# A change to a kernel

A Trainium2 kernel in raw Bass. Each change is traced through the code before it is run; then its result is given, and at the end why.

## The inputs

From the reference program:

~~~python
D_MODEL = 1024
BATCH = 1
SEQ = 256
DEPTH = 1
HEAD_DIM = 64
N_Q_HEADS = D_MODEL // HEAD_DIM
N_KV_HEADS = N_Q_HEADS // 4
Q_PER_KV = N_Q_HEADS // N_KV_HEADS
ATTN_WIDTH = N_Q_HEADS * HEAD_DIM
KV_WIDTH = N_KV_HEADS * HEAD_DIM
WINDOW = 128
ATTN_BLOCK = 128
ROPE_THETA = 10000.0
CONV_WIDTH = D_MODEL
CONV_KERNEL = 3
N_BRANCH = 2
IN_WIDTH = ATTN_WIDTH + 2 * KV_WIDTH + 3 * CONV_WIDTH + N_BRANCH * D_MODEL
N_EXPERTS = 32
TOP_K = 4
D_FF = D_MODEL
SWIGLU_LIMIT = 7.0
SWIGLU_ALPHA = 1.702
MOE_BLOCK = 128
RMS_EPS = 1e-5
kernel_name = "hybrid_swa_shortconv_moe_block"
_drawn_inputs = setup_inputs
def setup_inputs(seed: int = 0) -> dict:
    key = jax.random.key(seed)
    ks = jax.random.split(key, 20)
    f32 = jnp.float32
    nrm = lambda k, shape, s: jax.random.normal(k, shape, f32) * s
    L = DEPTH
    return {
        "x": nrm(ks[0], (BATCH, SEQ, D_MODEL), 1.0),
        "g_mix": 1.0 + nrm(ks[1], (L, D_MODEL), 0.02),
        "w_in": nrm(ks[2], (L, D_MODEL, IN_WIDTH), D_MODEL ** -0.5),
        "b_in": nrm(ks[3], (L, IN_WIDTH), 0.02),
        "sinks": nrm(ks[4], (L, N_Q_HEADS), 0.5),
        "w_conv": nrm(ks[5], (L, CONV_KERNEL, CONV_WIDTH), CONV_KERNEL ** -0.5),
        "w_attn_o": nrm(ks[6], (L, ATTN_WIDTH, D_MODEL), ATTN_WIDTH ** -0.5),
        "w_conv_o": nrm(ks[7], (L, CONV_WIDTH, D_MODEL), CONV_WIDTH ** -0.5),
        "w_out": nrm(ks[8], (L, D_MODEL, D_MODEL), D_MODEL ** -0.5),
        "g_ffn": 1.0 + nrm(ks[9], (L, D_MODEL), 0.02),
        "w_router": nrm(ks[10], (L, D_MODEL, N_EXPERTS), D_MODEL ** -0.5),
        "b_router": nrm(ks[11], (L, N_EXPERTS), 0.01),
        "w_gate": nrm(ks[12], (L, N_EXPERTS, D_MODEL, D_FF), D_MODEL ** -0.5),
        "b_gate": nrm(ks[13], (L, N_EXPERTS, D_FF), 0.02),
        "w_up": nrm(ks[14], (L, N_EXPERTS, D_MODEL, D_FF), D_MODEL ** -0.5),
        "b_up": nrm(ks[15], (L, N_EXPERTS, D_FF), 0.02),
        "w_down": nrm(ks[16], (L, N_EXPERTS, D_FF, D_MODEL), D_FF ** -0.5),
        "b_down": nrm(ks[17], (L, N_EXPERTS, D_MODEL), 0.02),
        "g_final": 1.0 + nrm(ks[18], (D_MODEL,), 0.02),
    }
def setup_inputs(seed=0):
    import zlib
    import numpy as np
    out = dict(_drawn_inputs(seed))
    spreads = {}
    factors = {'sinks': 4.911, 'b_gate': 6.776, 'b_up': 8.0, 'b_down': 6.53, 'g_final': 2.902}
    for name, (base, spread) in spreads.items():
        noise = np.random.default_rng([zlib.crc32(name.encode()), seed]).standard_normal(out[name].shape)
        drawn = base * np.exp(spread * noise) if base else spread * noise
        out[name] = __import__('jax').numpy.asarray(drawn.astype(out[name].dtype))
    for name, factor in factors.items():
        out[name] = (out[name] * factor).astype(out[name].dtype)
    return out
~~~

## The kernel

This version passes the check below. Parts that the changes do not touch are left out, as marked.

~~~python
from contextlib import ExitStack
import concourse.bass as bass
import numpy as np
from concourse import mybir
F32 = mybir.dt.float32
F32R = mybir.dt.float32r
BF16 = mybir.dt.bfloat16
I32 = mybir.dt.int32
U32 = mybir.dt.uint32
ALU = mybir.AluOpType
ACT = mybir.ActivationFunctionType
AX = mybir.AxisListType
P = 128
D = 1024
KB = D // P
T = 256
TT = T // P
HD = 64
NQ = D // HD
NKV = NQ // 4
NE = 32
TOPK = 4
EPS = 1e-5
LIMIT, ALPHA = 7.0, 1.702
CW = 64
# ... lines 26 to 28 left out
NEVER = 999.0
MASKED = -3.0e38
PW = 256
NIN = 6 * NKV + 2
NP1 = NIN + 12
# ... lines 34 to 36 left out
EP = 12
UNROLL = 4
assert EP * UNROLL % RING == 0 and NE % UNROLL == 0
C_ID = 0
C_COL, C_HALF = 128, 129
# ... lines 42 to 61 left out
    half = HD // 2
# ... lines 63 to 72 left out
        self.eng, self.sem, self.n, self.base = eng, sem, 0, 0
    def link(self, ins):
        ins.then_inc(self.sem, 1)
        self.n += 1
        self.eng.wait_ge(self.sem, self.base + self.n)
    def begin_loop(self, i, per_turn):
        self.at, self.per_turn, self.before = self.n, per_turn, self.base
        self.base = self.before + i * per_turn
    def end_loop(self, turns):
        assert self.n - self.at == self.per_turn, (self.n - self.at, self.per_turn)
        self.base = self.before
        self.n = self.at + self.per_turn * turns
def hybrid_block(nc, A, out):
    ctx = ExitStack()
    with ctx:
        def sb(name, shape, dt=F32):
            return ctx.enter_context(nc.sbuf_tensor(name, shape, dt))
        def sem(name):
            return ctx.enter_context(nc.semaphore(name))
        ring_at = -(-nc.sbuf_base // 32) * 32
        ring = sb("ring", [P, RING, KB * PW])
        cst = sb("cst", [P, C_W])
        xres = sb("xres", [P, TT, D])
        normed_at = -(-nc.sbuf_base // 32) * 32
        normed = sb("normed", [P, TT, D])
        ph1_at = -(-nc.sbuf_base // 32) * 32
        h2b = sb("h2b", [P, 3, TT, D], BF16)
        mt_at = -(-nc.sbuf_base // 32) * 32
        mt = sb("mt", [P, KB, T])
        gbc = sb("gbc", [P, D])
# ... lines 103 to 117 stand in the diff
        novt = sb("novt", [P, 1], I32)
        psum = ctx.enter_context(nc.psum_tensor("psum", [P, 8, 512], F32))
# ... lines 120 to 131 left out
        ph1 = nc.alloc_sbuf_tensor_at("ph1", [P, 3072], F32, offset=ph1_at)
        kT = ph1[:, 0:512].rearrange("p (b t) -> p b t", b=2)
# ... lines 134 to 139 stand in the diff
        raw = work[:, 3072:3584].rearrange("p (b t) -> p b t", b=2)
        swp = work[:, 3584:4096].rearrange("p (b t) -> p b t", b=2)
# ... lines 142 to 145 left out
        S = work[:, 256:512]
        xe = work[:, 512:1024].rearrange("p (k c) -> p k c", k=KB)
        gm = work[:, 1024:1536]
        sg = work[:, 1536:2048]
# ... lines 150 to 156 stand in the diff
        top8 = work[:, 4416:4432].rearrange("p (t k) -> p t k", t=TT)
        topf = work[:, 4432:4448].rearrange("p (t k) -> p t k", t=TT)
        topw = work[:, 4448:4456].rearrange("p (t k) -> p t k", t=TT)
        tops = work[:, 4456:4458]
# ... lines 161 to 163 left out
        wT = sb("wT", [NE, T])
# ... lines 165 to 168 left out
        posO = work[:, 4608:4608 + TT * NJ].rearrange("p (t j) -> p t j", t=TT)
        wgtO = work[:, 4608 + 2 * NJ:4608 + 4 * NJ].rearrange("p (t j) -> p t j", t=TT)
        eid = sb("eid", [1, NJ], I32)
# ... lines 172 to 178 stand in the diff
        bias_full = [sem("bias_full0"), sem("bias_full1")]
        dve_step, act_step, pool_step = sem("dve_step"), sem("act_step"), sem("pool_step")
        ssq_ready, ms_ready, rstd_ready, normed_ready = (sem("ssq_ready"), sem("ms_ready"), sem("rstd_ready"),
                                                         sem("normed_ready"))
        par_turned, par_ready, x_turned, hT_ready = sem("par_turned"), sem("par_ready"), sem("x_turned"), sem("hT_ready")
# ... lines 184 to 192 left out
        cc_ready, u_ready, vcur_ready = sem("cc_ready"), sem("u_ready"), sem("vcur_ready")
        z_ready, gates_ready = sem("z_ready"), sem("gates_ready")
        scores_ready, max_ready, p_ready, exp_ready = (sem("scores_ready"), sem("max_ready"), sem("p_ready"),
# ... lines 196 to 202 stand in the diff
        nov_ready, wgt_ready, wT_turned, wT_ready = (sem("nov_ready"), sem("wgt_ready"), sem("wT_turned"),
# ... lines 204 to 214 stand in the diff
        experts = [A[n].rearrange("l e (k p) n -> (l e) p k n", p=P) for n in ("w_up", "w_gate", "w_down")]
        KCOL, VCOL = D // PW, D // PW + 1
        first = (D + 512) // PW
# ... lines 218 to 225 left out
        def _(sp):
# ... lines 227 to 233 left out
            for t in range(TT):
                sp.dma_start(xres[:, t, :], A["x"][0, t * P:(t + 1) * P, :]).then_inc(x_in, 16)
# ... lines 236 to 241 stand in the diff
            def slot_split(n):
                sp.wait_ge(wL0_ready, n + (1 - RING1))
                sp.wait_ge(wL1_ready, n + (1 - RING1))
# ... lines 245 to 287 left out
            sp.wait_ge(nov_ready, 1)
            nov = sp.value_load(novt[0:1, 0:1], min_val=0, max_val=NJ)
# ... lines 290 to 303 stand in the diff
                return psum[:, b, lo:lo + n]
            def project_T(b, n, par, src, wait=None):
# ... lines 306 to 315 left out
            def project(b, n, par, src):
# ... lines 317 to 319 left out
                for t in range(TT):
                    for k in range(KB):
                        for x, w in ((low, wH), (high, wH), (high, wL)):
                            mm = pe.matmul(bank(b, t * PW, PW).rearrange("p (m n) -> p m n", m=2),
# ... lines 324 to 338 stand in the diff
                    mm = pe.matmul(bank(3 + k // 2, (k % 2) * T + t * P, P), xres[:, t, k * P:(k + 1) * P],
                                   diag[:, t, :], start=True, stop=True)
# ... lines 341 to 345 left out
            with pe.Fori(0, NKV) as i:
# ... lines 347 to 377 left out
                for kb in range(2):
                    for h in range(2):
                        mm = pe.matmul(o[64 * h:64 * h + 64, :, 1, :], vcur[:, kb, :],
                                       pT[:, 4 + 2 * h + kb:4 + 2 * h + kb + 5:4, :], start=(kb == 0), stop=(kb == 1),
                                       tile_position=(0, 64 * h))
# ... lines 383 to 388 stand in the diff
                    if n >= NIN + 3:
                        pe.wait_ge(branch_read, n - NIN - 2)
# ... lines 391 to 396 left out
            pe.wait_ge(merged_ready, NKV)
            for i in range(NKV):
                if i == 3:
# ... lines 400 to 414 stand in the diff
            pe.matmul(bank(7, 96, NE), one16, Mb[:, 0, :], start=True, stop=False)
# ... lines 416 to 421 stand in the diff
                    for t in range(TT):
                        for part in range(3):
                            mm = pe.matmul(bank(6, k * CW, CW), h2b[:, part, t, k * P:(k + 1) * P], G[:, t, :],
                                           start=(t == 0 and part == 0), stop=(t == TT - 1 and part == 2))
                mm.then_inc(gathered, 1)
            def wide(b, src, c, first_r, uses, bias):
# ... lines 428 to 433 left out
                for r in range(first_r, first_r + 4):
# ... lines 435 to 437 left out
                    for k2 in range(2):
                        k = 2 * (r % 4) + k2
                        for h in range(2):
                            mm = pe.matmul(psum[64 * h:64 * h + 64, b, :], src[:, k, :], w[:, k2, h * 512:(h + 1) * 512],
# ... lines 442 to 456 stand in the diff
                    tr = pe.transpose(bank(4, t * P, P), Gw[:, t, :, :].rearrange("p h c -> p (h c)"), ident)
                tr.then_inc(S_turned, 1)
            def turn_act(j):
                pe.wait_ge(act_ready, j + 1)
# ... lines 461 to 497 stand in the diff
                for t in range(TT):
                    pe.transpose(psum[0:NE, 6, t * P:(t + 1) * P], pos[:, t, 0:NE], ident)
# ... lines 500 to 509 left out
                for t in range(TT):
                    pe.matmul(bank(6, 352 + (2 + t) * NJ, NJ), posT[:, t * P:(t + 1) * P], ovE, start=True, stop=False)
                    mm = pe.matmul(bank(6, 352 + (2 + t) * NJ, NJ), ones[0:NE, :], ovK, start=False, stop=True)
                mm.then_inc(ov_pe, 1)
# ... lines 514 to 529 stand in the diff
                for t in range(TT):
                    nc.scalar.activation(normed[:, t, :], xres[:, t, :], ACT.Square,
                                         accum_out=small[:, col + t:col + t + 1]).then_inc(ssq_ready, 1)
# ... lines 533 to 543 left out
            def split_high(n, s, uses, par, fresh=False):
                act_e.wait_ge(slot_full[s], uses)
                for m in range(2):
                    if not fresh:
                        act_e.wait_ge(blocks_done, n * 2 + (m - 3))
                    nc.scalar.copy(wH[:, par, m, :, :],
                                   ring[:, s, :].rearrange("p (k n) -> p k n", k=KB)[:, :, m * P:(m + 1) * P],
                                   ).then_inc(wH_ready, 1)
            def split_high_in_turn(i, c):
                split_high(i * 6 + (2 + c), (2 + c) % RING1, i * 32 + 16 * ((2 + c) // RING1 + 1), c % 2)
# ... lines 554 to 562 left out
            for b in range(2):
# ... lines 564 to 569 stand in the diff
                a = 64 * (kv % 2)
# ... lines 571 to 577 stand in the diff
                    ins = nc.scalar.activation(raw[:, b, :], psum[:, 2, b * T:(b + 1) * T], ACT.Identity,
                                               bias=bT[:, bass.ds(i * 2 + b, 1)])
# ... lines 580 to 613 left out
                act_e.wait_ge(o_ready, i + 1)
# ... lines 615 to 641 stand in the diff
            def take_act(j):
                act_e.wait_ge(act_turned, j + 1)
                nc.scalar.copy(aT.rearrange("p (h b) c -> p b h c", h=2),
                               psum[:, 5, :].rearrange("p (b h c) -> p b h c", b=4, h=2)).then_inc(aT_ready, 1)
            def take_y(used):
                act_e.wait_ge(weights_used, used)
                nc.scalar.copy(ysb, psum[:, 7, :]).then_inc(ysb_ready, 1)
# ... lines 649 to 675 stand in the diff
            steps = Steps(dve, dve_step)
            def ms(col):
                v.tensor_scalar(small[:, col + 2:col + 4], small[:, col:col + 2], 1.0 / D, EPS, ALU.mult,
                                ALU.add).then_inc(ms_ready, 1)
# ... lines 680 to 689 left out
            def split_low(n, par):
# ... lines 691 to 693 left out
                v.tensor_tensor(wL[:, p2, 1, :, :], ring[:, s, :].rearrange("p (k n) -> p k n", k=KB)[:, :, P:2 * P],
                                wH[:, p2, 1, :, :].bitcast(F32), ALU.subtract).then_inc(wL1_ready, 1)
# ... lines 696 to 703 stand in the diff
            dve.wait_ge(rstd_ready, 1)
            for t in range(TT):
# ... lines 706 to 712 stand in the diff
                v.scalar_tensor_tensor(hL[:, k, :], psum[:, 3 + k // 2, (k % 2) * T:(k % 2 + 1) * T], g1T[:, k:k + 1],
                                       hH[:, k, :].bitcast(F32), ALU.mult, ALU.subtract).then_inc(hT_ready, 1)
# ... lines 715 to 717 left out
            dve.wait_ge(cst_in, 32)
# ... lines 719 to 724 stand in the diff
                            ALU.add).then_inc(bank6_read, 1)
            with dve.Fori(0, NKV) as i:
# ... lines 727 to 749 left out
                for b in range(2):
                    ins = v.scalar_tensor_tensor(u[:, b, 2:T + 2], psum[:, 1, b * T:(b + 1) * T],
# ... lines 752 to 755 left out
                for tap in range(3):
                    for b in range(2):
# ... lines 758 to 760 left out
                        else:
                            ins = v.scalar_tensor_tensor(ycv[:, b, :], u[:, b, tap:tap + T], w, ycv[:, b, :], ALU.mult, ALU.add)
# ... lines 763 to 769 left out
                for b in range(2):
                    ins = v.scalar_tensor_tensor(ycv[:, b, :],
# ... lines 772 to 786 left out
            for gate in (gc, ga):
                for i in range(NKV):
# ... lines 789 to 798 left out
                    v.tensor_tensor(raw, part.rearrange("p (m t) -> p m t", m=2), gc[:, 2 * i:2 * i + 2, :],
                                    ALU.add).then_inc(msum_ready, 1)
# ... lines 801 to 809 stand in the diff
                dve.wait_ge(blocks_done, 2 * (n + 1))
# ... lines 811 to 825 stand in the diff
            v.tensor_tensor(topw, top8[:, :, 0:TOPK], top8[:, :, 0:1].broadcast_to([P, TT, TOPK]),
                            ALU.subtract).then_inc(shifted_ready, 1)
# ... lines 828 to 831 left out
            for t in range(TT):
                ins = v.tensor_tensor(onehot[:, t], count_up[:, 0:NE].unsqueeze(1).broadcast_to([P, TOPK, NE]),
                                      topf[:, t, 0:TOPK].unsqueeze(2).broadcast_to([P, TOPK, NE]), ALU.is_equal)
            steps.link(ins)
            for t in range(TT):
# ... lines 837 to 860 stand in the diff
            def one_hot_weights(j, table, weights, at):
# ... lines 862 to 865 left out
            def swiglu(j, used):
# ... lines 867 to 874 left out
                v.tensor_tensor(act, uc, sg, ALU.mult).then_inc(act_ready, 1)
# ... lines 876 to 897 stand in the diff
                v.tensor_copy(posT, psum[0:NE, 6, 0:T])
# ... lines 899 to 916 left out
                dve.wait_ge(ov_dve, 3)
# ... lines 918 to 946 stand in the diff
            def split_low(n, s, par):
# ... lines 948 to 952 left out
            with pool.Fori(0, NKV) as i:
                for c in range(1, 7):
# ... lines 955 to 958 left out
                    if c == 5:
                        pool.wait_ge(zH_ready, i + 1)
                        g.tensor_tensor(zL[:, bass.ds(i * 2, 2), :], ycv, zH[:, bass.ds(i * 2, 2), :].bitcast(F32),
# ... lines 962 to 975 stand in the diff
    import concourse.bacc as _bacc
# ... lines 977 to 988 left out
~~~

## The check

Each version is built for the chip and then run in the instruction-level simulator with its race detector on. The run must end, and the outputs must be finite and agree with the reference within bounds. A version can fail by a data race, a semaphore race, a deadlock, NaN or inf, wrong values, a read of memory that it has not written, or a refusal by the build. The simulator fills memory that was never written with NaN and refuses most reads of bytes that still belong to an earlier tile.

## Change 1, to the kernel above

~~~diff
--- before.py
+++ after.py
@@ -103,15 +103,15 @@
         wr = sb("wr", [P, KB, NE])
         brow = sb("brow", [33, 2 * D])
         work = sb("work", [P, 5120])
-        params = sb("params", [84, P])
-        parT = sb("parT", [P, 84])
+        params = sb("params", [92, P])
+        parT = sb("parT", [P, 92])
         snk = sb("snk", [P, NQ])
         brt = sb("brt", [P, NE])
         small = sb("small", [P, 64])
         G = sb("G", [P, TT, CW], BF16)
         tri16 = sb("tri16", [P, 2 * P], BF16)
-        pos = sb("pos", [P, TT, NE + 1])
-        wgt = sb("wgt", [P, TT, NE + 1])
+        pos = sb("pos", [P, TT, NE])
+        wgt = sb("wgt", [P, TT, NE])
         Mf = sb("Mf", [P, TT, NE])
         Mb = sb("Mb", [P, TT, NE], BF16)
         cnt = sb("cnt", [P, NE])
@@ -134,6 +134,7 @@
         V = ph1[:, 512:1024].rearrange("p (a c) -> p a c", a=TT)
         vcur = ph1[:, 1024:1152].rearrange("p (a c) -> p a c", a=TT)
         q = ph1[:, 1152:1664].rearrange("p (b t) -> p b t", b=2)
+        xT = ph1[:, 0:2048].rearrange("p (k t) -> p k t", k=KB)
         diag = work[:, 0:2 * P].rearrange("p (t c) -> p t c", t=TT)
         sm = work[:, 0:1536]
         pT = work[:, 1536:3072].rearrange("p (n q) -> p n q", q=P)
@@ -150,7 +151,8 @@
         uc = work[:, 2048:2560]
         act = work[:, 2560:3072]
         aT = work[:, 3072:3584].rearrange("p (k c) -> p k c", k=KB)
-        bdn = work[0:NE, 2560:3584]
+        bdn = mt[0:NE, 0:4, :].rearrange("e k t -> e (k t)")
+        G0 = work[:, 1024:1152].rearrange("p (t c) -> p t c", t=TT)
         ysb = work[:, 3584:4096]
         onehot = work[:, 4096:4352].rearrange("p (t k e) -> p t k e", t=TT, k=TOPK)
         lg = work[:, 4352:4416].rearrange("p (t e) -> p t e", t=TT)
@@ -172,7 +174,7 @@
         ident, tri, ones = cst[:, C_ID:C_ID + P], cst[:, C_TRI:C_TRI + P], cst[:, C_ONE:C_ONE + P]
         iota = cst[:, C_IOTA:C_IOTA + CW]
         count_up = cst[:, C_UP:C_UP + CW]
-        g1T, bT, wcT = parT[:, 0:8], parT[:, 8:60], parT[:, 60:84]
+        g1T, bT, wcT, g2T = parT[:, 0:8], parT[:, 8:60], parT[:, 60:84], parT[:, 84:92]
         slot_full = [sem(f"slot_full{s}") for s in range(RING)]
         weights_used = sem("weights_used")
         x_in, par_in, cst_in, small_in = sem("x_in"), sem("par_in"), sem("cst_in"), sem("small_in")
@@ -196,7 +198,8 @@
                                                        sem("exp_ready"))
         pT_turned, pT_ready, o_ready = sem("pT_turned"), sem("pT_ready"), sem("o_ready")
         branch_read, merged_ready, x1_ready = sem("branch_read"), sem("merged_ready"), sem("x1_ready")
-        h2T_turned, h2T_ready, logits_ready = sem("h2T_turned"), sem("h2T_ready"), sem("logits_ready")
+        xT_turned, xT_ready, logits_ready = sem("xT_turned"), sem("xT_ready"), sem("logits_ready")
+        wr_ready, xn_ready = sem("wr_ready"), sem("xn_ready")
         part_ready, rest_ready = sem("part_ready"), sem("rest_ready")
         shifted_ready, topexp_ready, M_ready, ranks_ready = (sem("shifted_ready"), sem("topexp_ready"),
                                                              sem("M_ready"), sem("ranks_ready"))
@@ -204,11 +207,12 @@
                                                      sem("wT_ready"))
         G_ready, Gw_ready, gathered, xe_ready = sem("G_ready"), sem("Gw_ready"), sem("gathered"), sem("xe_ready")
         gmin_ready, sig_ready, act_ready = sem("gmin_ready"), sem("sig_ready"), sem("act_ready")
-        act_turned, aT_ready, S_turned, S_ready, ysb_ready, scattered = (
-            sem("act_turned"), sem("aT_ready"), sem("S_turned"), sem("S_ready"), sem("ysb_ready"), sem("scattered"))
+        act_turned, aT_ready, S_turned, S_ready, ysb_ready, sums_ready = (
+            sem("act_turned"), sem("aT_ready"), sem("S_turned"), sem("S_ready"), sem("ysb_ready"), sem("sums_ready"))
         ov_pe, ov_dve = sem("ov_pe"), sem("ov_dve")
         bdn_in = sem("bdn_in")
-        gfin_in, x2_ready, out_ready, out_done = sem("gfin_in"), sem("x2_ready"), sem("out_ready"), sem("out_done")
+        gfin_in, out_ready, last_ready, out_done = sem("gfin_in"), sem("out_ready"), sem("last_ready"), sem("out_done")
+        scaled_ready, last_ssq_ready = sem("scaled_ready"), sem("last_ssq_ready")
         def pieces(w):
             return w.rearrange("(k p) n -> p k n", p=P)
         w_in, w_ao, w_co, w_o = (pieces(A[n][0]) for n in ("w_in", "w_attn_o", "w_conv_o", "w_out"))
@@ -236,6 +240,7 @@
             sp.dma_start(params[0:8, :], A["g_mix"][0].rearrange("(r c) -> r c", c=P)).then_inc(par_in, 16)
             sp.dma_start(params[8:60, :], A["b_in"][0].rearrange("(r c) -> r c", c=P)).then_inc(par_in, 16)
             sp.dma_start(params[60:84, :], A["w_conv"][0].rearrange("j (r c) -> (j r) c", c=P)).then_inc(par_in, 16)
+            sp.dma_start(params[84:92, :], A["g_ffn"][0].rearrange("(r c) -> r c", c=P)).then_inc(par_in, 16)
             load1(0, w_in[:, :, KCOL * PW:(KCOL + 1) * PW])
             load1(1, w_in[:, :, VCOL * PW:(VCOL + 1) * PW])
             load1(2, w_in[:, :, 0:PW])
@@ -290,14 +295,16 @@
             with sp.If(nov > 0):
                 sp.wait_ge(ov_dve, 3)
                 with sp.Fori(0, nov) as j:
-                    sp.wait_ge(scattered, j + (NE + 1))
+                    sp.wait_ge(weights_used, j * EP + NE * EP)
                     e = sp.value_load(eid[0:1, bass.ds(j, 1)], min_val=0, max_val=NE - 1)
                     load_bias(e, 0)
                     for r in range(EP):
                         load_piece(e, 0, r)
+            sp.wait_ge(out_ready, 1)
+            sp.dma_start(out[0, 0:P, :], normed[:, 0, :]).then_inc(out_done, 16)
             sp.wait_ge(out_ready, 2)
-            sp.dma_start(out[0].rearrange("(t p) d -> p t d", p=P), normed[:, :, :]).then_inc(out_done, 16)
-            sp.wait_ge(out_done, 16)
+            sp.dma_start(out[0, P:2 * P, 0:512], normed[:, 1, 0:512]).then_inc(out_done, 16)
+            sp.wait_ge(out_done, 48)
         @block.tensor
         def _(pe):
             def bank(b, lo=0, n=512):
@@ -324,15 +331,9 @@
                                            x[:, k, t * P:(t + 1) * P], w[:, par, :, k, :],
                                            start=(k == 0 and x is low), stop=(k == KB - 1 and w is wL))
                 mm.then_inc(blocks_done, 2)
-            def turn_normed(done):
-                for k in range(KB):
-                    for t in range(TT):
-                        tr = pe.transpose(bank(3 + k // 2, (k % 2) * T + t * P, P), normed[:, t, k * P:(k + 1) * P], ident)
-                    if k % 2:
-                        tr.then_inc(done, 1)
             pe.wait_ge(cst_in, 16)
-            pe.wait_ge(par_in, 48)
-            pe.transpose(bank(7, 0, 84), params[:, :], ident[0:84, 0:84]).then_inc(par_turned, 1)
+            pe.wait_ge(par_in, 64)
+            pe.transpose(bank(7, 0, 92), params[:, :], ident[0:92, 0:92]).then_inc(par_turned, 1)
             pe.wait_ge(diag_ready, 1)
             for k in range(KB):
                 for t in range(TT):
@@ -383,6 +384,26 @@
                 mm.then_inc(o_ready, 1)
                 pe.wait_ge(z_ready, i + 1)
                 pe.wait_ge(gates_ready, i * 2 + 2)
+            def turn_x(i):
+                pe.wait_ge(x1_ready, i + 1)
+                for k in range(2 * i, 2 * i + 2):
+                    for t in range(TT):
+                        tr = pe.transpose(bank(3 + i, (k % 2) * T + t * P, P), xres[:, t, k * P:(k + 1) * P], ident)
+                tr.then_inc(xT_turned, 1)
+            def route(i):
+                if i == 0:
+                    pe.wait_ge(wr_ready, 1)
+                pe.wait_ge(xT_ready, i + 1)
+                for t in range(TT):
+                    for k in range(2 * i, 2 * i + 2):
+                        mm = pe.matmul(bank(7, t * NE, NE), xT[:, k, t * P:(t + 1) * P], wr[:, k, :],
+                                       start=(k == 0), stop=(k == KB - 1), skip_group_check=True)
+                if i == 3:
+                    mm.then_inc(logits_ready, 1)
+            def seed(t, h):
+                pe.wait_ge(x1_ready, 3 + h)
+                pe.matmul(bank(2 * t + h), ident, xres[:, t, h * 512:(h + 1) * 512], start=True, stop=False,
+                          skip_group_check=True)
             n = NIN
             for src in ((zH, zL), (aH, aL)):
                 for i in range(NKV):
@@ -400,15 +421,17 @@
                     pe.wait_ge(x1_ready, 1)
                 project(n % 3, n, n % 2, (mH, mL))
                 n += 1
-            pe.wait_ge(normed_ready, 2)
-            turn_normed(h2T_turned)
-            pe.wait_ge(small_in, 16 * 5)
-            pe.wait_ge(h2T_ready, 4)
-            for t in range(TT):
-                for k in range(KB):
-                    mm = pe.matmul(bank(7, t * NE, NE), mt[:, k, t * P:(t + 1) * P], wr[:, k, :],
-                                   start=(k == 0), stop=(k == KB - 1))
-            mm.then_inc(logits_ready, 1)
+                if i >= 2:
+                    route(i - 2)
+                if i >= 1:
+                    turn_x(i - 1)
+            turn_x(3)
+            route(2)
+            seed(0, 0)
+            route(3)
+            seed(1, 0)
+            seed(0, 1)
+            seed(1, 1)
             pe.wait_ge(M_ready, 1)
             one16, tr16 = tri16[:, P:2 * P], tri16[:, 0:P]
             pe.matmul(bank(7, 64, NE), tr16, Mb[:, 0, :], start=True, stop=True)
@@ -416,6 +439,14 @@
             pe.matmul(bank(7, 96, NE), tr16, Mb[:, 1, :], start=False, stop=True)
             pe.matmul(bank(7, 128, NE), one16, Mb[:, 0, :], start=True, stop=False)
             pe.matmul(bank(7, 128, NE), one16, Mb[:, 1, :], start=False, stop=True).then_inc(ranks_ready, 1)
+            def gather_first():
+                pe.wait_ge(normed_ready, 2)
+                pe.wait_ge(G_ready, 1)
+                for k in range(KB):
+                    for t in range(TT):
+                        mm = pe.matmul(bank(6, k * CW, CW), normed[:, t, k * P:(k + 1) * P], G0[:, t, :],
+                                       start=(t == 0), stop=(t == TT - 1))
+                mm.then_inc(gathered, 1)
             def gather(nth):
                 pe.wait_ge(G_ready, nth + 1)
                 for k in range(KB):
@@ -442,15 +473,16 @@
                                            start=(bias is None and k == 0), stop=(k == KB - 1),
                                            tile_position=(0, 64 * h))
                     mm.then_inc(weights_used, 1)
-            def scatter(nth, chunk):
-                pe.wait_ge(ysb_ready, chunk + 1)
-                pe.wait_ge(S_ready, chunk + 1)
+            def scatter(nth, last=False):
+                pe.wait_ge(ysb_ready, nth)
+                pe.wait_ge(S_ready, nth)
                 for t in range(TT):
                     for h in range(2):
                         mm = pe.matmul(bank(2 * t + h), S[64 * h:64 * h + 64, t * P:(t + 1) * P],
                                        ysb[64 * h:64 * h + 64, :], start=False, stop=False, skip_group_check=True,
                                        tile_position=(64 * h, 0))
-                mm.then_inc(scattered, 1)
+                        if last:
+                            mm.then_inc(sums_ready, 1)
             def turn_weights(j):
                 pe.wait_ge(Gw_ready, j + 1)
                 for t in range(TT):
@@ -461,37 +493,46 @@
                 for b in range(4):
                     tr = pe.transpose(bank(5, b * P, P), act[:, b * P:(b + 1) * P], ident)
                 tr.then_inc(act_turned, 1)
-            pe.wait_ge(part_ready, 3)
-            pe.wait_ge(h2T_ready, 4)
-            gather(0)
-            pe.wait_ge(wgt_ready, 1)
-            for t in range(TT):
-                tr = pe.transpose(psum[0:NE, 5, t * P:(t + 1) * P], wgt[:, t, 0:NE], ident)
-            tr.then_inc(wT_turned, 1)
-            pe.wait_ge(wT_ready, 1)
-            pe.wait_ge(bdn_in, 16)
-            pe.wait_ge(x1_ready, NKV)
-            for t in range(TT):
-                for h in range(2):
-                    pe.matmul(bank(2 * t + h), wT[:, t * P:(t + 1) * P], bdn[:, h * 512:(h + 1) * 512], start=True,
-                              stop=False, skip_group_check=True)
-            with pe.Fori(0, NE // UNROLL) as it:
+            def add_routed_b_down():
+                pe.wait_ge(wT_ready, 1)
+                pe.wait_ge(bdn_in, 16)
+                for t in range(TT):
+                    for h in range(2):
+                        pe.matmul(bank(2 * t + h), wT[:, t * P:(t + 1) * P], bdn[:, h * 512:(h + 1) * 512], start=False,
+                                  stop=False, skip_group_check=True)
+            def turn(it, first=False, last=False):
                 def uses(s, p):
                     return it * (16 * UNROLL * EP // RING) + 16 * (uses1(s) + p // RING + 1)
                 for c in range(UNROLL):
                     j = it * UNROLL + c
                     pe.wait_ge(bias_full[c % 2], it * (32 * UNROLL // 2) + 32 * (c // 2 + 1))
                     pe.wait_ge(xe_ready, j + 1)
-                    pe.wait_ge(S_ready, j + 1)
+                    if last and c == UNROLL - 1:
+                        pe.wait_ge(wgt_ready, 1)
+                        for t in range(TT):
+                            tr = pe.transpose(psum[0:NE, 6, t * P:(t + 1) * P], wgt[:, t, :], ident)
+                        tr.then_inc(wT_turned, 1)
+                    if not (first and c == 0):
+                        pe.wait_ge(S_ready, j)
                     wide(4, xe, c, 0, uses, (c % 2, 0))
+                    if last and c == UNROLL - 1:
+                        add_routed_b_down()
                     wide(5, xe, c, 4, uses, (c % 2, 1))
-                    scatter(j, j)
-                    gather(j + 1)
+                    if not (first and c == 0):
+                        scatter(j)
+                    if not (last and c == UNROLL - 1):
+                        if first and c == 0:
+                            pe.wait_ge(part_ready, 3)
+                        gather(j + 1)
                     turn_act(j)
                     turn_weights(j)
                     pe.wait_ge(aT_ready, j + 1)
                     wide(7, aT, c, 8, uses, None)
-            scatter(NE, NE)
+            gather_first()
+            turn(0, first=True)
+            with pe.Fori(1, NE // UNROLL - 1) as it:
+                turn(it)
+            turn(NE // UNROLL - 1, last=True)
             pe.wait_ge(nov_ready, 1)
             nov = pe.value_load(novt[0:1, 0:1], min_val=0, max_val=NJ)
             with pe.If(nov > 0):
@@ -514,16 +555,18 @@
                 with pe.Fori(0, nov) as j:
                     def uses(s, p):
                         return j * 16 + 16 * (uses1(s) + NE * EP // RING + 1)
-                    gather(j + (NE + 1))
+                    gather(j + NE)
                     pe.wait_ge(bias_full[0], j * 32 + 32 * (NE // 2 + 1))
-                    pe.wait_ge(xe_ready, j + (NE + 2))
+                    pe.wait_ge(xe_ready, j + (NE + 1))
+                    pe.wait_ge(S_ready, j + NE)
                     wide(4, xe, 0, 0, uses, (0, 0))
                     wide(5, xe, 0, 4, uses, (0, 1))
+                    scatter(j + NE)
                     turn_act(j + NE)
                     turn_weights(j + NE)
                     pe.wait_ge(aT_ready, j + (NE + 1))
                     wide(7, aT, 0, 8, uses, None)
-                    scatter(j + (NE + 1), j + (NE + 1))
+            scatter(nov + NE, last=True)
         @block.scalar
         def _(act_e):
             def square_sums(col):
@@ -564,6 +607,7 @@
                 ins = nc.scalar.activation(raw[:, b, :], psum[:, 7, b * T:(b + 1) * T], ACT.Identity,
                                            bias=bT[:, 2 * KCOL + b:2 * KCOL + b + 1])
             ins.then_inc(raw_ready, 1)
+            split_high(3, 0, 32, 1)
             act_e.wait_ge(kz_ready, 1)
             act_e.wait_ge(rotated, 1)
             for kv in range(NKV):
@@ -571,7 +615,6 @@
                 for h in range(2):
                     nc.scalar.copy(kz[64 * h:64 * h + 64, kv, h, :], kT[a:a + 64, kv // 2, :]).then_inc(kz_ready, 1)
             with act_e.Fori(0, NKV) as i:
-                split_high_in_turn(i, 1)
                 act_e.wait_ge(blocks_done, i * 12 + 6)
                 act_e.wait_ge(rotated, i + 1)
                 for b in range(2):
@@ -615,27 +658,36 @@
                 nc.scalar.copy(aH[:, bass.ds(i * 2, 2), :].rearrange("p m t -> p (m t)"),
                                psum[:, 6, :]).then_inc(aH_ready, 1)
                 act_e.wait_ge(u_ready, i + 1)
+                split_high_in_turn(i, 7)
+            def take_x(i):
+                act_e.wait_ge(xT_turned, i + 1)
+                nc.scalar.copy(xT[:, 2 * i:2 * i + 2, :].rearrange("p k t -> p (k t)"), psum[:, 3 + i, :]).then_inc(xT_ready, 1)
             for n in range(NIN, NP1):
-                if n + 1 < NP1:
+                if NIN < n < NP1 - 1:
                     split_high(n + 1, (n + 1) % RING1, 16 * ((n + 1) // RING1 + 1), (n + 1) % 2)
                 i = n - NIN - NKV
                 if 0 <= i < NKV:
                     act_e.wait_ge(msum_ready, i + 1)
                     nc.scalar.copy(mH[:, 2 * i:2 * i + 2, :], raw).then_inc(mH_ready, 1)
-            act_e.wait_ge(merged_ready, NKV)
+                i = n - NIN - 2 * NKV
+                if i >= 0:
+                    if i:
+                        take_x(i - 1)
+                    act_e.wait_ge(x1_ready, i + 1)
+                    act_e.wait_ge(ssq_ready, TT * (i + 1))
+                    for t in range(TT):
+                        nc.scalar.activation(ph1[:, 2048 + t * PW:2048 + (t + 1) * PW], xres[:, t, i * PW:(i + 1) * PW],
+                                             ACT.Square, accum_out=small[:, 8 + 4 * t + i:9 + 4 * t + i],
+                                             ).then_inc(ssq_ready, 1)
             act_e.dma_start(bdn, A["b_down"][0]).then_inc(bdn_in, 16)
-            act_e.wait_ge(x1_ready, NKV)
-            square_sums(6)
+            act_e.wait_ge(rstd_ready, 2)
+            nc.scalar.activation(normed[:, 1, :], xres[:, 1, :], ACT.Copy, scale=small[:, 21:22]).then_inc(xn_ready, 1)
+            act_e.wait_ge(shifted_ready, 1)
+            nc.scalar.activation(topw, topw, ACT.Exp).then_inc(topexp_ready, 1)
             act_e.wait_ge(normed_ready, 2)
-            for b in range(4):
-                act_e.wait_ge(h2T_turned, b + 1)
-                nc.scalar.copy(mt[:, 2 * b:2 * b + 2, :].rearrange("p k t -> p (k t)"), psum[:, 3 + b, :]).then_inc(h2T_ready, 1)
+            act_e.wait_ge(logits_ready, 1)
             nc.scalar.copy(h2b[:, 0, :, :], normed[:, :, :]).then_inc(part_ready, 1)
             act_e.dma_start(gbc[:, :], A["g_final"].rearrange("(a d) -> a d", a=1).partition_broadcast(P)).then_inc(gfin_in, 16)
-            act_e.wait_ge(shifted_ready, 1)
-            nc.scalar.activation(topw, topw, ACT.Exp).then_inc(topexp_ready, 1)
-            act_e.wait_ge(rest_ready, 1)
-            nc.scalar.copy(h2b[:, 1, :, :], normed[:, :, :]).then_inc(part_ready, 1)
             def take_gathered(nth):
                 act_e.wait_ge(gathered, nth + 1)
                 nc.scalar.copy(xe.rearrange("p k c -> p (k c)"), psum[:, 6, :]).then_inc(xe_ready, 1)
@@ -649,27 +701,44 @@
             def squash(j):
                 act_e.wait_ge(gmin_ready, j + 1)
                 nc.scalar.activation(sg, gm, ACT.Sigmoid, scale=ALPHA).then_inc(sig_ready, 1)
-            act_e.wait_ge(ysb_ready, 1)
-            take_gathered(0)
-            act_e.wait_ge(wT_turned, 1)
-            nc.scalar.copy(wT[:, :], psum[0:NE, 5, 0:256]).then_inc(wT_ready, 1)
-            with act_e.Fori(0, NE // UNROLL) as it:
+            def turn(it, last=False):
                 for c in range(UNROLL):
                     j = it * UNROLL + c
+                    if last and c == UNROLL - 1:
+                        act_e.wait_ge(wT_turned, 1)
+                        nc.scalar.copy(wT[:, :], psum[0:NE, 6, 0:T]).then_inc(wT_ready, 1)
                     squash(j)
-                    take_gathered(j + 1)
+                    if last and c == UNROLL - 1:
+                        nc.scalar.activation(small[:, 63:64], cst[:, C_HALF:C_HALF + 1], ACT.Square)
+                    else:
+                        take_gathered(j + 1)
                     take_act(j)
                     take_y(it * (UNROLL * EP) + (c + 1) * EP)
+            take_gathered(0)
+            act_e.wait_ge(rest_ready, 1)
+            nc.scalar.copy(h2b[:, 1, :, :], normed[:, :, :]).then_inc(part_ready, 1)
+            turn(0)
+            with act_e.Fori(1, NE // UNROLL - 1) as it:
+                turn(it)
+            turn(NE // UNROLL - 1, last=True)
             act_e.wait_ge(nov_ready, 1)
             nov = act_e.value_load(novt[0:1, 0:1], min_val=0, max_val=NJ)
             with act_e.If(nov > 0):
                 with act_e.Fori(0, nov) as j:
-                    take_gathered(j + (NE + 1))
+                    take_gathered(j + NE)
                     squash(j + NE)
                     take_act(j + NE)
                     take_y(j * EP + (NE + 1) * EP)
-            act_e.wait_ge(x2_ready, 1)
-            square_sums(48)
+            act_e.wait_ge(part_ready, 3)
+            for b in range(4):
+                act_e.wait_ge(sums_ready, b + 1)
+                nc.scalar.activation(ph1[:, b * 512:(b + 1) * 512], psum[:, b, :], ACT.Square,
+                                     accum_out=small[:, 48 + b:49 + b]).then_inc(last_ssq_ready, 1)
+            act_e.wait_ge(scaled_ready, 4)
+            act_e.wait_ge(rstd_ready, 4)
+            nc.scalar.activation(normed[:, 1, 512:], normed[:, 1, 512:], ACT.Copy, scale=small[:, 55:56]).then_inc(last_ready, 1)
+            act_e.wait_ge(last_ready, 1)
+            act_e.dma_start(out[0, P:2 * P, 512:D], normed[:, 1, 512:]).then_inc(out_done, 16)
         @block.vector
         def _(dve):
             v = nc.vector
@@ -696,8 +765,6 @@
             def split_low_in_turn(i, c):
                 split_low(i * 6 + (2 + c), (2 + c, c % 2))
             v.memset(u[:, :, 0:2], 0.0)
-            v.memset(pos[:, :, NE:NE + 1], NEVER)
-            v.memset(wgt[:, :, NE:NE + 1], 0.0)
             dve.wait_ge(cst_in, 16)
             dve.wait_ge(ssq_ready, 2)
             ms(0)
@@ -706,7 +773,7 @@
                 ins = v.tensor_scalar(diag[:, t, :], ident, small[:, 4 + t:5 + t], None, ALU.mult)
             ins.then_inc(diag_ready, 1)
             dve.wait_ge(par_turned, 1)
-            v.tensor_copy(parT[:, :], psum[:, 7, 0:84]).then_inc(par_ready, 1)
+            v.tensor_copy(parT[:, :], psum[:, 7, 0:92]).then_inc(par_ready, 1)
             dve.wait_ge(par_ready, 1)
             for k in range(KB):
                 dve.wait_ge(hH_ready, 2 * (k // 2) + 2)
@@ -719,6 +786,8 @@
             steps.link(v.tensor_copy(tri16[:, :], cst[:, C_TRI:C_TRI + 2 * P]))
             dve.wait_ge(raw_ready, 1)
             rotate(kT)
+            dve.wait_ge(small_in, 16 * 5)
+            v.tensor_tensor(wr[:, :, :], wr[:, :, :], g2T.unsqueeze(2).broadcast_to([P, KB, NE]), ALU.mult).then_inc(wr_ready, 1)
             dve.wait_ge(blocks_done, 4)
             dve.wait_ge(small_in, 16 * 5)
             v.tensor_tensor(V, psum[:, 6, :].rearrange("p (t c) -> p t c", t=TT), bv.unsqueeze(1).broadcast_to([P, TT, PW]),
@@ -801,9 +870,6 @@
                     dve.wait_ge(mH_ready, i + 1)
                     v.tensor_tensor(mL[:, 2 * i:2 * i + 2, :], raw, mH[:, 2 * i:2 * i + 2, :].bitcast(F32),
                                     ALU.subtract).then_inc(merged_ready, 1)
-            dve.wait_ge(merged_ready, NKV)
-            v.memset(S, 0.0).then_inc(S_ready, 1)
-            v.memset(ysb, 0.0).then_inc(ysb_ready, 1)
             for i in range(NKV):
                 if n + 1 < NP1:
                     split_low(n + 1, None)
@@ -811,15 +877,19 @@
                 xs = xres[:, :, i * PW:(i + 1) * PW]
                 v.tensor_tensor(xs, psum[:, n % 3, :].rearrange("p (t c) -> p t c", t=TT), xs, ALU.add).then_inc(x1_ready, 1)
                 n += 1
-            dve.wait_ge(ssq_ready, 4)
-            ms(6)
+            dve.wait_ge(ssq_ready, 2 + TT * NKV)
+            steps.link(v.tensor_reduce(small[:, 16:18], small[:, 8:16].rearrange("p (t i) -> p t i", t=TT), AX.X, ALU.add))
+            ms(16)
+            dve.wait_ge(xT_turned, 4)
+            v.tensor_copy(xT[:, 6:8, :].rearrange("p k t -> p (k t)"), psum[:, 6, :]).then_inc(xT_ready, 1)
             dve.wait_ge(rstd_ready, 2)
+            v.scalar_tensor_tensor(normed[:, 0, :], xres[:, 0, :], small[:, 20:21], gbc[:, :], ALU.mult,
+                                   ALU.mult).then_inc(normed_ready, 1)
+            dve.wait_ge(logits_ready, 1)
             for t in range(TT):
-                v.scalar_tensor_tensor(normed[:, t, :], xres[:, t, :], small[:, 10 + t:11 + t], gbc[:, :], ALU.mult,
-                                       ALU.mult).then_inc(normed_ready, 1)
-            dve.wait_ge(logits_ready, 1)
-            steps.link(v.tensor_tensor(lg, psum[:, 7, 0:2 * NE].rearrange("p (t e) -> p t e", t=TT),
-                                       brt[:, :].unsqueeze(1).broadcast_to([P, TT, NE]), ALU.add))
+                ins = v.scalar_tensor_tensor(lg[:, t, :], psum[:, 7, t * NE:(t + 1) * NE], small[:, 20 + t:21 + t], brt[:, :],
+                                             ALU.mult, ALU.add)
+            steps.link(ins)
             for t in range(TT):
                 ins = v.max(top8[:, t, :], lg[:, t, :])
             steps.link(ins)
@@ -837,24 +907,12 @@
                 ins = v.tensor_reduce(Mf[:, t, :], onehot[:, t].rearrange("p k e -> p e k"), AX.X, ALU.add)
             steps.link(ins)
             v.tensor_copy(Mb[:, :, :], Mf[:, :, :]).then_inc(M_ready, 1)
-            dve.wait_ge(topexp_ready, 1)
-            steps.link(v.tensor_reduce(tops, topw, AX.X, ALU.add))
-            steps.link(v.reciprocal(tops, tops))
-            steps.link(v.tensor_tensor(topw, topw, tops.unsqueeze(2).broadcast_to([P, TT, TOPK]), ALU.mult))
-            for t in range(TT):
-                ins = v.tensor_tensor(onehot[:, t], onehot[:, t], topw[:, t, :].unsqueeze(2).broadcast_to([P, TOPK, NE]),
-                                      ALU.mult)
-            steps.link(ins)
-            for t in range(TT):
-                ins = v.tensor_reduce(wgt[:, t, 0:NE], onehot[:, t].rearrange("p k e -> p e k"), AX.X, ALU.add)
-            ins.then_inc(wgt_ready, 1)
             dve.wait_ge(ranks_ready, 1)
             steps.link(v.scalar_tensor_tensor(pos[:, :, 0:NE], psum[:, 7, 64:128].rearrange("p (t e) -> p t e", t=TT),
                                               -NEVER, Mf[:, :, :], ALU.add, ALU.mult))
             steps.link(v.tensor_scalar(pos[:, :, 0:NE], pos[:, :, 0:NE], NEVER, None, ALU.add))
             def one_hot(nth, table, at):
-                if not isinstance(nth, int):
-                    dve.wait_ge(gathered, nth)
+                dve.wait_ge(gathered, nth)
                 for t in range(TT):
                     ins = v.tensor_scalar(G[:, t, :], iota, table[:, t, at], None, ALU.is_equal)
                 ins.then_inc(G_ready, 1)
@@ -876,22 +934,41 @@
             def take_weights(j):
                 dve.wait_ge(S_turned, j + 1)
                 v.tensor_copy(S, psum[:, 4, 0:256]).then_inc(S_ready, 1)
-            one_hot(0, pos, slice(0, 1))
+            for t in range(TT):
+                ins = v.tensor_scalar(G0[:, t, :], iota, pos[:, t, 0:1], None, ALU.is_equal)
+            ins.then_inc(G_ready, 1)
+            dve.wait_ge(topexp_ready, 1)
+            steps.link(v.tensor_reduce(tops, topw, AX.X, ALU.add))
+            steps.link(v.reciprocal(tops, tops))
+            steps.link(v.tensor_tensor(topw, topw, tops.unsqueeze(2).broadcast_to([P, TT, TOPK]), ALU.mult))
+            for t in range(TT):
+                ins = v.tensor_tensor(onehot[:, t], onehot[:, t], topw[:, t, :].unsqueeze(2).broadcast_to([P, TOPK, NE]),
+                                      ALU.mult)
+            steps.link(ins)
+            for t in range(TT):
+                ins = v.tensor_reduce(wgt[:, t, :], onehot[:, t].rearrange("p k e -> p e k"), AX.X, ALU.add)
+            ins.then_inc(wgt_ready, 1)
             steps.link(v.tensor_copy(cnt[:, :], psum[:, 7, 128:128 + NE]))
             for k in range(NK):
                 ins = v.tensor_scalar(more[:, k * NE:(k + 1) * NE], cnt[:, :], float((k + 1) * CAP), None, ALU.is_gt)
             steps.link(ins)
             steps.link(v.tensor_reduce(small[:, 54:55], more[:, :], AX.X, ALU.add))
             v.tensor_copy(novt[:, :], small[:, 54:55]).then_inc(nov_ready, 1)
-            with dve.Fori(0, NE // UNROLL) as it:
-                steps.begin_loop(it, UNROLL)
+            dve.wait_ge(wgt_ready, 1)
+            def turn(it, last=False):
                 for c in range(UNROLL):
                     j = it * UNROLL + c
                     one_hot_weights(j, pos, wgt, bass.ds(j, 1))
-                    one_hot(j + 1, pos, bass.ds(j + 1, 1))
+                    if not (last and c == UNROLL - 1):
+                        one_hot(j + 1, pos, bass.ds(j + 1, 1))
                     swiglu(j, it * (UNROLL * EP) + c * EP)
                     take_weights(j)
-                steps.end_loop(NE // UNROLL)
+            turn(0)
+            with dve.Fori(1, NE // UNROLL - 1) as it:
+                steps.begin_loop(it - 1, UNROLL)
+                turn(it)
+                steps.end_loop(NE // UNROLL - 2)
+            turn(NE // UNROLL - 1, last=True)
             nov = dve.value_load(novt[0:1, 0:1], min_val=0, max_val=NJ)
             with dve.If(nov > 0):
                 dve.wait_ge(ov_pe, 1)
@@ -918,29 +995,42 @@
                 at0 = steps.n
                 with dve.Fori(0, nov) as j:
                     steps.begin_loop(j, 1)
-                    one_hot(j + (NE + 1), posO, bass.ds(j, 1))
+                    one_hot(j + NE, posO, bass.ds(j, 1))
                     one_hot_weights(j + NE, posO, wgtO, bass.ds(j, 1))
                     swiglu(j + NE, j * EP + NE * EP)
                     take_weights(j + NE)
                     steps.base = steps.before
-            dve.wait_ge(scattered, nov + (NE + 1))
-            for t in range(TT):
-                ins = v.tensor_tensor(xres[:, t, :], psum[:, 2 * t:2 * t + 2, :].rearrange("p h n -> p (h n)"), xres[:, t, :], ALU.add)
-            ins.then_inc(x2_ready, 1)
-            dve.wait_ge(ssq_ready, 6)
-            ms(48)
+            dve.wait_ge(gfin_in, 16)
+            dve.wait_ge(part_ready, 3)
+            def scale(b):
+                dve.wait_ge(last_ssq_ready, b + 1)
+                t, half = b // 2, slice(b % 2 * 512, (b % 2 + 1) * 512)
+                v.tensor_tensor(normed[:, t, half], psum[:, b, :], gbc[:, half], ALU.mult).then_inc(scaled_ready, 1)
+            def last_ms(t):
+                dve.wait_ge(last_ssq_ready, 2 * t + 2)
+                steps.link(v.tensor_tensor(small[:, 56 + t:57 + t], small[:, 48 + 2 * t:49 + 2 * t],
+                                           small[:, 49 + 2 * t:50 + 2 * t], ALU.add))
+                v.tensor_scalar(small[:, 52 + t:53 + t], small[:, 56 + t:57 + t], 1.0 / D, EPS, ALU.mult,
+                                ALU.add).then_inc(ms_ready, 1)
+            scale(0)
+            last_ms(0)
+            scale(1)
             dve.wait_ge(rstd_ready, 3)
-            dve.wait_ge(gfin_in, 16)
-            for t in range(TT):
-                v.scalar_tensor_tensor(normed[:, t, :], xres[:, t, :], small[:, 52 + t:53 + t], gbc[:, :], ALU.mult,
-                                       ALU.mult).then_inc(out_ready, 1)
+            dve.wait_ge(scaled_ready, 2)
+            v.tensor_scalar(normed[:, 0, :], normed[:, 0, :], small[:, 54:55], None, ALU.mult).then_inc(out_ready, 1)
+            scale(2)
+            last_ms(1)
+            scale(3)
+            dve.wait_ge(rstd_ready, 4)
+            dve.wait_ge(scaled_ready, 3)
+            v.tensor_scalar(normed[:, 1, 0:512], normed[:, 1, 0:512], small[:, 55:56], None, ALU.mult).then_inc(out_ready, 1)
         @block.gpsimd
         def _(pool):
             g = nc.gpsimd
-            def rstd(nth, col):
+            def rstd(nth, col, n=2):
                 pool.wait_ge(ms_ready, nth)
-                g.tensor_tensor(small[:, col + 4:col + 6], small[:, col + 2:col + 4],
-                                cst[:, C_HALF:C_HALF + 1].broadcast_to([P, 2]), ALU.pow).then_inc(rstd_ready, 1)
+                g.tensor_tensor(small[:, col + 4:col + 4 + n], small[:, col + 2:col + 2 + n],
+                                cst[:, C_HALF:C_HALF + 1].broadcast_to([P, n]), ALU.pow).then_inc(rstd_ready, 1)
             g.memset(kz, 0.0).then_inc(kz_ready, 1)
             pool.wait_ge(cst_in, 16)
             rstd(1, 0)
@@ -962,14 +1052,17 @@
                                         ALU.subtract).then_inc(zL_ready, 1)
             for n in range(NIN + 1, NP1):
                 split_low(n, n % RING1, n % 2)
-            rstd(2, 6)
+            rstd(2, 16)
+            pool.wait_ge(xn_ready, 1)
+            g.tensor_tensor(normed[:, 1, :], normed[:, 1, :], gbc[:, :], ALU.mult).then_inc(normed_ready, 1)
             pool.wait_ge(part_ready, 1)
-            pool.wait_ge(h2T_turned, 4)
+            pool.wait_ge(gathered, 1)
             g.tensor_tensor(normed[:, :, :], normed[:, :, :], h2b[:, 0, :, :], ALU.subtract).then_inc(rest_ready, 1)
             pool.wait_ge(part_ready, 2)
             pool.wait_ge(rest_ready, 1)
             g.tensor_tensor(h2b[:, 2, :, :], normed[:, :, :], h2b[:, 1, :, :], ALU.subtract).then_inc(part_ready, 1)
-            rstd(3, 48)
+            rstd(3, 50, 1)
+            rstd(4, 51, 1)
 _INS = ["x", "g_mix", "w_in", "b_in", "sinks", "w_conv", "w_attn_o", "w_conv_o", "w_out", "g_ffn", "w_router", "b_router",
         "w_gate", "b_gate", "w_up", "b_up", "w_down", "b_down", "g_final"]
 def kernel(**inputs):
~~~

### Trace

1. Hunks, in order.
 - Sizes: `params`/`parT` grow to 92, and `pos`/`wgt` lose a column.
 - Views: `xT` = ph1[0:2048], `bdn` moves into `mt`, `G0` = work[1024:1152], `g2T` = parT[84:92].
 - Semaphores: `xT_*`, `wr_ready`, `xn_ready`, `sums_ready`, `last_ready`, `scaled_ready` and `last_ssq_ready` are new; `h2T_*`, `scattered` and `x2_ready` go.
 - SP: a fourth `par_in` load, the overflow wait on `weights_used`, and two of the output's three DMAs.
 - PE: `turn_x` (banks 3..6), `route` (bank 7), `seed` (banks 0..3), `gather_first`, a late `scatter`, and peeled first and last turns.
 - ACT: an earlier `split_high`, `take_x`, piecewise squares, and a final scale.
 - DVE: `wr` scaled by g2T, logits scaled by rstd, peeled turns, and a new tail.
 - Pool: half of `normed`, and `rstd` with width n.

2. Parameters. The rows loaded are 0:8, 8:60, 60:84 and 84:92, four DMAs, so 64. PE waits `par_in, 64`, transposes into bank(7,0,92), and DVE copies 0:92. Every row has a writer. `wr` is multiplied after `small_in` 80 and after the `parT` copy, and PE waits `wr_ready` in `route(0)`. The growth is tiny.

3. The early weight split. `split_high(3, 0, 32, 1)` replaces c=1 of trip 0. Trip i now ends with c=7: n = 6i+9, par 1. The old trip i+1 with c=1 gives 6(i+1)+3 = 6i+9. With the same slot 0 (RING1 being 3 by the literal call), the slot count is 32i+64 in both forms. At i=3, n=27 = NIN+1, and the later loop skips n=NIN, so it starts at 28. No block is missed or split twice.

4. Do the x1 and xT counts close? ACT waits `ssq_ready` 2, 4, 6, 8 before its pairs, and DVE waits 10 = 2+TT·NKV. ACT supplies `xT_ready` 1..3, and DVE supplies the fourth after `ssq_ready` 10. ACT's i=3 squares follow `take_x(2)`, so DVE's increment cannot stand in for an earlier one. PE order is project(i=1), turn_x(0), project(i=2), route(0), turn_x(1), and so on. ACT at i=2 does split_high(37), then take_x(1), which needs turn_x(1), which needs x1_ready 2. Nothing in that chain needs a later ACT instruction. No cycle.

5. Aliases. `xT` uses ph1[0:2048] and the square scratch uses 2048:2560, of 3072. h2b shares those bytes, and its first write waits `logits_ready`, which follows every read of xT. `bdn` in `mt` is loaded after ACT has waited x1_ready 4, when all output projections have read their operands. G0 lies under gm, and gm is first written after the first `wide`, behind `gather_first` on PE.

6. The seeds. Projections 34, 35, 36, 37 use banks 1, 2, 0, 1. seed(0,0) writes bank 0 after x1_ready 3 (n=36 read). seed(1,0) writes bank 2, read at x1_ready 2. seed(0,1) writes bank 1 after x1_ready 4. seed(1,1) writes bank 3, read by take_x(0) before route(0). Each seed covers all 512 columns with start=True, so the bits are set everywhere, and later `start=False` scatters and `add_routed_b_down` add to it.

7. `route` in bank 7, by hand. The code is `for t` then `for k in range(2 * i, 2 * i + 2)`, writing `bank(7, t * NE, NE)` with `start=(k == 0)`.
 - route(0): t=0,k=0 starts: the bank's bits are cleared, and columns 0:32 are written with bits set. t=0,k=1 adds.
 - t=1,k=0 starts again: columns 32:64 are written. k=1 adds there.
 - route(1): t=0,k=2 with start=False on columns 0:32.
 Are the bits of columns 0:32 still set at that moment? The Trainium skill's PSUM page says `first_mm` clears the bits of the whole 2 KiB bank on the quadrants written, whichever bytes it writes, and that a second open group's start makes the first group's next matmul overwrite. Both outputs cover all 128 partitions of bank 7. So t=1,k=0 cleared columns 0:32, and nothing set them again.

8. Following it. t=0,k=2 overwrites the sum of k=0,1; k=3..7 then add. Columns 32:64 keep their bits, since there is no further start, so t=1 is complete. The t=0 logits come from k=2..7 only: 768 of 1024 features. The removed code ran all eight k for one t before the next t's start, so its order never reopened a group. `skip_group_check=True` switches off a check and does not alter the bits. The later reads stay finite: DVE scales the partial logits by small[20], adds brt, and runs `v.max`.

9. Effect. For the first 128 tokens a quarter of the dot product is absent, with logits of order one, so the top 4 of 32 experts change for many tokens and the softmax weights change for the rest. The expert biases are enlarged about 6 to 8 times, so a wrong expert moves the output visibly. Could the run stop earlier? The remaining places are taken next.

10. Expert turns. Turn 0, c=0 skips S_ready and scatter. At j=1, `wide` waits S_ready 1 and scatter(1) waits ysb_ready 1. At j=31, xe_ready 32 comes from gather(31), and the wgt transposes use bank 6 after that read. ACT copies wT before squash(31), and PE needs it before `wide(5)`. ACT's copy waits only wT_turned, so this closes. S is rewritten after S_turned j+1, behind scatter(j) on PE. ysb is rewritten after weights_used (j+1)·12, likewise behind scatter(j). The last scatter waits nov+32 for both, which is 32+nov increments each.

11. part_ready. The third increment (Pool) needs rest_ready, then ACT's part 1 copy. Pool's subtraction waits gathered 1, so gather_first has read normed. PE waits part_ready 3 before gather(1). ACT makes xe first and then part 1, which suits Pool's order.

12. Tail. ms_ready reaches 3 and 4. rstd(3,50,1) reads small 52 and writes 54; rstd(4,51,1) reads 53 and writes 55. sums_ready rises once per bank. DVE's scale reads bank b after ACT's square of it is complete (`last_ssq_ready, b + 1`), so the two engines do not meet there. out_done reaches 16+16+16 = 48. ACT's last scale waits scaled_ready 4.

13. Weighing. No hang, race or unwritten read was found. The fault in step 7 occurs on every schedule, since PE issues these matmuls in a fixed order, and it yields finite, wrong routing for tokens 0..127. The forecast is an output mismatch.

Verdict before the run: it gives wrong values (chance of passing: 5 in 100).

### Result

The version deadlocked.

~~~text
DeadlockException: Deadlock detected!
simulate(): machine quiescent with 9 timeline(s) still parked — deadlock:
  Core 0: DVE waits for an instruction of its own.
  The program has branches, so an instruction said to be still to come may never run.
  Core 0: DVE is stuck at I-4975 (TensorScalarPtr, kernel.py:1013): dve_step (Sem123) is 92 and must be >= 104. DVE I-4984 (TensorTensor, kernel.py:1011) would add 1, but comes 5 instructions after this wait, on the same engine.
  Core 0: SP is stuck at I-671 (DMACopy, kernel.py:304): out_ready (Sem196) is 0 and must be >= 1. DVE I-4980 (TensorScalarPtr, kernel.py:1020) would add 1, but comes 3 instructions after I-4975, where DVE is stuck; 1 more instruction would add to it.
  Core 0: ACT is stuck at I-4149 (EventSemaphore, just before kernel.py:739): scaled_ready (Sem199) is 1 and must be >= 4. DVE I-4977 (TensorTensor, kernel.py:1008) would add 1, but comes 1 instruction after I-4975, where DVE is stuck; 2 more instructions would add to it.
  Core 0: PL is stuck at I-5118 (TensorTensor, kernel.py:1032): ms_ready (Sem127) is 2 and must be >= 3. DVE I-4975 (TensorScalarPtr, kernel.py:1013) would add 1, but DVE is stuck at it; 1 more instruction would add to it.
  Core 0: PE is stuck at I-5129 (EventSemaphore, just after kernel.py:481): barrier_Pool_Activation_PE_D
~~~

## Trying a fix

DVE is parked in `last_ms(0)`: `dve_step` stands at 92 and 104 is asked. The message's last line, for PE, is cut. `link` adds one to `self.n` as each line is traced, so the links under `dve.If(nov > 0)` count even where that branch is skipped. The `tensor_tensor` of `last_ms(0)` should need 93; the other 11 match skipped links, likely ten before the overflow loop and its one per turn. Before the change no DVE link followed the branch; the `steps.link` in `last_ms` set this off. ACT, SP and Pool wait behind DVE. A count independent of `nov` is needed; a semaphore used only in the tail gives it whether or not the branch runs. Separately, step 7 holds: `start=(k == 0)` at t=1 clears t=0's bits in bank 7, so with the two groups interleaved in one bank, only the first matmul of `route` may start.

~~~diff
--- before.py
+++ after.py
@@ -214,4 +214,5 @@
         gfin_in, out_ready, last_ready, out_done = sem("gfin_in"), sem("out_ready"), sem("last_ready"), sem("out_done")
         scaled_ready, last_ssq_ready = sem("scaled_ready"), sem("last_ssq_ready")
+        last_step = sem("last_step")
         def pieces(w):
             return w.rearrange("(k p) n -> p k n", p=P)
@@ -398,5 +399,5 @@
                     for k in range(2 * i, 2 * i + 2):
                         mm = pe.matmul(bank(7, t * NE, NE), xT[:, k, t * P:(t + 1) * P], wr[:, k, :],
-                                       start=(k == 0), stop=(k == KB - 1), skip_group_check=True)
+                                       start=(k == 0 and t == 0), stop=(k == KB - 1), skip_group_check=True)
                 if i == 3:
                     mm.then_inc(logits_ready, 1)
@@ -1007,7 +1008,8 @@
                 t, half = b // 2, slice(b % 2 * 512, (b % 2 + 1) * 512)
                 v.tensor_tensor(normed[:, t, half], psum[:, b, :], gbc[:, half], ALU.mult).then_inc(scaled_ready, 1)
+            last_steps = Steps(dve, last_step)
             def last_ms(t):
                 dve.wait_ge(last_ssq_ready, 2 * t + 2)
-                steps.link(v.tensor_tensor(small[:, 56 + t:57 + t], small[:, 48 + 2 * t:49 + 2 * t],
+                last_steps.link(v.tensor_tensor(small[:, 56 + t:57 + t], small[:, 48 + 2 * t:49 + 2 * t],
                                            small[:, 49 + 2 * t:50 + 2 * t], ALU.add))
                 v.tensor_scalar(small[:, 52 + t:53 + t], small[:, 56 + t:57 + t], 1.0 / D, EPS, ALU.mult,
~~~

`last_step` is incremented and awaited at 1 and then 2, on either path, so `ms_ready` reaches 3 and 4 and the tail drains. In `route(0)` the t=0, k=0 matmul clears the bank; t=1, k=0 then finds clear bits and overwrites, and later matmuls add to both column ranges. One more semaphore is taken. The remaining risk is a race or mismatch in the new tail or the peeled turns that the deadlock hid. Chance of passing: 80 in 100.

The patched version passed the check.

The run confirms both hunks together: the program ends and its values agree; it was not run on a chip. The `last_step` hunk cures the hang at the cost of a semaphore; the sum is still waited for before the scale reads it. The `route` hunk was not tested alone, so its need is not proven. "should need 93; the other 11" is false: 92 already includes the first sum, so 12 are missing. `steps.begin_loop(j, 1)` accounts for one of them; that the other eleven stand earlier in the branch, not the "likely ten" of the try, is inferred, since not all of that branch's lines are printed.

## Why change 1 failed

A count raised while the program is built is true only if every counted instruction runs, and as often as it was counted; the code of `link` decides this. Previously the tail had no link: its order came from `scattered`, `x2_ready`, `ssq_ready` and `rstd_ready`, so the inflated count was never used. A chip would hang too: the Trainium skill's page on debugging hangs lists unsatisfiable semaphore waits as a cause.

The trace in hindsight. Step 12 went wrong. It checked `ms_ready`, `sums_ready`, `scaled_ready` and `out_done`, but not the `steps.link` in `last_ms`. So its "ms_ready reaches 3 and 4" and "out_done reaches 16+16+16 = 48" are false: `ms_ready` stopped at 2 and the waits for the output were never met. The printed `self.eng.wait_ge(self.sem, self.base + self.n)`, used after `with dve.If(nov > 0):`, called for that check. `steps.base = steps.before` restores only the base, not `n`. Step 13's "No hang" and its forecast of an output mismatch fall with it.

Steps 7 and 8 hold by the Trainium skill's PSUM page. The hang stopped the first run before any output was compared, so that fault's effect was never run. The patched version does not have it, since its one start in `route` comes at t=0, k=0.

To carry over. When a change adds a wait from a build-time counter after a runtime `If` or a loop with a runtime trip count, compare the threshold with the increments that really run on each path: the branch skipped, the branch taken, and each trip count the loop can have. Too few increments hang the wait; too many let it pass early.
